# A change to a kernel

A Trainium2 kernel in Tile. Each change is traced through the code before it is run; then its result is given, and at the end why.

## The inputs

From the reference program:

~~~python
D_MODEL = 2048
BATCH = 1
SEQ = 256
DEPTH = 1
N_MIXERS = 2
N_HEADS = 16
HEAD_DIM = D_MODEL // N_HEADS
MOBA_BLOCK = 256
MOBA_TOPK = 3
Q_CHUNK = 64
CONV_WIDTH = 31
N_GROUPS = 4
EXPERTS_PER_GROUP = 8
TOP_K_EXPERTS = 2
D_EXPERT = D_MODEL // 4
LN_EPS = 1e-5
NEG_INF = -1e30
DEEPNORM_ALPHA = (2.0 * DEPTH) ** 0.25
DEEPNORM_BETA = (8.0 * DEPTH) ** -0.25
N_ATTN_LAYERS = (DEPTH + N_MIXERS - 1) // N_MIXERS
N_CONV_LAYERS = DEPTH // N_MIXERS
kernel_name = "hybrid_moba_conformer_hmoe_deepnorm"
_drawn_inputs = setup_inputs
def setup_inputs(seed: int = 0) -> dict:
    key = jax.random.key(seed)
    ks = jax.random.split(key, 24)
    D, F, G, E = D_MODEL, D_EXPERT, N_GROUPS, EXPERTS_PER_GROUP
    f32 = jnp.float32
    nrm = lambda k, shape, s: jax.random.normal(k, shape, f32) * s
    ones_n = lambda k, shape: 1.0 + 0.02 * jax.random.normal(k, shape, f32)
    qkv_scale = jnp.concatenate([jnp.ones((2 * D,), f32), jnp.full((D,), DEEPNORM_BETA, f32)])
    return {
        "x": jax.random.normal(ks[0], (BATCH, SEQ, D), f32),
        "attn_w_qkv": nrm(ks[1], (N_ATTN_LAYERS, D, 3 * D), D ** -0.5) * qkv_scale,
        "attn_w_o": nrm(ks[2], (N_ATTN_LAYERS, D, D), DEEPNORM_BETA * D ** -0.5),
        "conv_w_pw1": nrm(ks[3], (N_CONV_LAYERS, D, 2 * D), D ** -0.5),
        "conv_b_pw1": nrm(ks[4], (N_CONV_LAYERS, 2 * D), 0.02),
        "conv_w_dw": nrm(ks[5], (N_CONV_LAYERS, CONV_WIDTH, D), CONV_WIDTH ** -0.5),
        "conv_b_dw": nrm(ks[6], (N_CONV_LAYERS, D), 0.02),
        "conv_ln_g": ones_n(ks[7], (N_CONV_LAYERS, D)),
        "conv_ln_b": nrm(ks[8], (N_CONV_LAYERS, D), 0.02),
        "conv_w_pw2": nrm(ks[9], (N_CONV_LAYERS, D, D), DEEPNORM_BETA * D ** -0.5),
        "mix_ln_g": ones_n(ks[10], (DEPTH, D)),
        "mix_ln_b": nrm(ks[11], (DEPTH, D), 0.02),
        "moe_w_grp": nrm(ks[12], (DEPTH, D, G), D ** -0.5),
        "moe_b_grp": nrm(ks[13], (DEPTH, G), 0.01),
        "moe_w_rt": nrm(ks[14], (DEPTH, D, G, E), D ** -0.5),
        "moe_b_rt": nrm(ks[15], (DEPTH, G, E), 0.01),
        "moe_w_gate": nrm(ks[16], (DEPTH, G, E, D, F), D ** -0.5),
        "moe_w_up": nrm(ks[17], (DEPTH, G, E, D, F), D ** -0.5),
        "moe_w_down": nrm(ks[18], (DEPTH, G, E, F, D), DEEPNORM_BETA * F ** -0.5),
        "ffn_ln_g": ones_n(ks[19], (DEPTH, D)),
        "ffn_ln_b": nrm(ks[20], (DEPTH, D), 0.02),
    }
def setup_inputs(seed=0):
    import zlib
    import numpy as np
    out = dict(_drawn_inputs(seed))
    spreads = {}
    factors = {'moe_b_grp': 25.932, 'moe_b_rt': 29.125, 'ffn_ln_g': 8.497, 'ffn_ln_b': 8.367}
    for name, (base, spread) in spreads.items():
        noise = np.random.default_rng([zlib.crc32(name.encode()), seed]).standard_normal(out[name].shape)
        drawn = base * np.exp(spread * noise) if base else spread * noise
        out[name] = __import__('jax').numpy.asarray(drawn.astype(out[name].dtype))
    for name, factor in factors.items():
        out[name] = (out[name] * factor).astype(out[name].dtype)
    return out
~~~

## The kernel

This version passes the check below.

~~~python
from contextlib import ExitStack
import concourse.bass as bass
import concourse.tile as tile
from concourse import mybir
from concourse._compat import with_exitstack
from concourse.masks import make_identity
F32 = mybir.dt.float32
F32R = mybir.dt.float32r
BF16 = mybir.dt.bfloat16
I32 = mybir.dt.int32
AF = mybir.ActivationFunctionType
ALU = mybir.AluOpType
AX = mybir.AxisListType
P = 128
D = 2048
NT = 2
NCH = D // P
GRP = 4
EPG = 8
NE = GRP * EPG
NR = GRP + NE
NQ = NE // 4
CAP = 64
FURTHER_AT = 2
LAST_POOL = ((0, 2, 3), (0, 2))
ALPHA = 2.0 ** 0.25
EPS = 1e-5
SCALE = P ** -0.5
S_X, S_XH, S_XL, S_OH, S_OL, S_QK, S_WS = (0, 1), (2, 3), (4, 5), (6, 7), (8, 9), (10, 11), (12, 13, 14)
S_TMP, S_V, S_RING = 15, 23, tuple(range(16, 23))
S_XNH, S_XNL, S_XG, S_O2, S_YS = S_XH, S_XL, S_OH, 12, 14
S_RING2_EARLY, S_RING2_LATE = (10, 11, 23), (8, 9, 13, 15)
class Rot:
    def __init__(self, items):
        self.items, self.n = list(items), 0
    def __call__(self):
        self.n += 1
        return self.items[(self.n - 1) % len(self.items)]
@with_exitstack
def hybrid_kernel(ctx: ExitStack, tc: tile.TileContext, x, w_qkv, w_o, ln1_g, ln1_b, w_grp, b_grp,
                  w_rt, b_rt, w_gate, w_up, w_down, ln2_g, ln2_b, out):
    nc = tc.nc
    cst = ctx.enter_context(tc.tile_pool(name="cst", bufs=1))
    big = ctx.enter_context(tc.tile_pool(name="big", bufs=1))
    sm = ctx.enter_context(tc.tile_pool(name="sm", bufs=2))
    pp = ctx.enter_context(tc.tile_pool(name="pp", bufs=1, space=bass.MemoryType.PSUM))
    def slot(i, shape, name, dt=F32):
        return big.tile(shape, dt, name=name, tag=f"s{i}")
    def bank(i, shape, name, dt=F32):
        return pp.tile(shape, dt, name=name, tag=f"b{i}")
    x_v = x[0].rearrange("(tt p) d -> tt p d", p=P)
    xs = [slot(S_X[tt], [P, D], f"xs{tt}") for tt in range(NT)]
    ring1 = Rot(S_RING)
    def load_x(j):
        for tt in range(NT):
            nc.sync.dma_start(out=xs[tt][:, j * 512:(j + 1) * 512], in_=x_v[tt][:, j * 512:(j + 1) * 512])
    def load_w(w, j, col, width, name, pieces=1):
        nch = D // width
        t = slot(ring1(), [P, nch, width], name)
        src = w[0].rearrange("(j c p) n -> j p c n", c=nch, p=P)[j]
        step = nch // pieces
        for i in range(pieces):
            nc.sync.dma_start(out=t[:, i * step:(i + 1) * step], in_=src[:, i * step:(i + 1) * step, col:col + width])
        return t
    first = []
    for j in range(4):
        load_x(j)
        first.append(load_w(w_qkv, j, 0, 512, f"wfirst{j}", pieces=4 if j == 0 else 1))
    ident = cst.tile([P, P], F32, name="ident")
    make_identity(nc, ident)
    tmp = slot(S_TMP, [P, D], "tmp")
    dist = tmp[:, 0:384]
    wr = tmp[:, 384:960].rearrange("p (c r) -> p c r", c=NCH)
    gw = tmp[:, 960:1536].rearrange("p (c r) -> p c r", c=NCH)
    ones = tmp[:, 1536:1664]
    brow = tmp[0:1, 1664:1664 + NR]
    gbs = tmp[:, 1728:1728 + 2 * NR].rearrange("p (i r) -> p i r", i=2)
    gbn = tmp[:, 1856:1856 + 2 * NCH].rearrange("p (i c) -> p i c", i=2)
    dist_i = sm.tile([P, 384], I32, name="dist_i", tag="pr")
    nc.gpsimd.iota(dist_i[:, 0:128], pattern=[[1, 128]], base=0, channel_multiplier=-1)
    nc.gpsimd.iota(dist_i[:, 128:384], pattern=[[1, 256]], base=-128, channel_multiplier=-1)
    nc.gpsimd.tensor_copy(dist, dist_i)
    nc.gpsimd.affine_select(out=dist[:, 0:128], in_=dist[:, 0:128], pattern=[[-1, 128]],
                            compare_op=ALU.is_ge, fill=-1e31, base=0, channel_multiplier=1)
    nc.gpsimd.affine_select(out=dist[:, 128:384], in_=dist[:, 128:384], pattern=[[-1, 256]],
                            compare_op=ALU.is_ge, fill=-1e31, base=128, channel_multiplier=1)
    zero = tmp[:, 1920:2048].bitcast(BF16)
    nc.vector.memset(tmp[:, 1920:2048], 0.0)
    def keep_warm(n, b):
        t = bank(b, [P, 256], f"idle{b}")
        for i in range(n):
            ins = nc.tensor.matmul(t, zero[:, 0:P], zero, start=i == 0, stop=i == n - 1)
        return ins
    keep_warm(18, 0)
    warm = cst.tile([P, 1], F32, name="warm")
    nc.scalar.activation(warm, tmp[:, 1920:1921], AF.Exp)
    xh = [slot(s, [P, 8, 256], f"xh{i}", F32R) for i, s in enumerate(S_XH)]
    xl = [slot(s, [P, 8, 256], f"xl{i}", F32R) for i, s in enumerate(S_XL)]
    tb = Rot([4, 5, 6, 7])
    for c2 in range(NCH // 2):
        pt = bank(tb(), [P, 2, 256], f"xt{c2}")
        for cc in range(2):
            for tt in range(NT):
                c = 2 * c2 + cc
                nc.tensor.transpose(pt[:, cc, tt * P:(tt + 1) * P], xs[tt][:, c * P:(c + 1) * P], ident)
        i, k = divmod(2 * c2, 8)
        nc.scalar.copy(xh[i][:, k:k + 2, :], pt)
        nc.vector.tensor_sub(xl[i][:, k:k + 2, :], pt, xh[i][:, k:k + 2, :].bitcast(F32))
    ws = Rot(S_WS)
    def split_w(wt, half, name, pieces=1):
        nch, width = wt.shape[1:]
        t = slot(ws(), [P, 2, nch // 2, width], name, F32R)
        src = wt[:, half * nch // 2:(half + 1) * nch // 2, :]
        for i in range(pieces):
            c = slice(i * nch // 2 // pieces, (i + 1) * nch // 2 // pieces)
            nc.scalar.copy(t[:, 0, c], src[:, c])
            nc.vector.tensor_sub(t[:, 1, c], src[:, c], t[:, 0, c].bitcast(F32))
        return t
    accb = Rot([0, 1, 2, 3])
    oth = [slot(s, [P, 8, 256], f"oth{i}", F32R) for i, s in enumerate(S_OH)]
    otl = [slot(s, [P, 8, 256], f"otl{i}", F32R) for i, s in enumerate(S_OL)]
    vall = slot(S_V, [P, 2, 2, 512], "v")
    def mm3(dst, ah, al, bh, bl, start, stop, **kw):
        nc.tensor.matmul(dst, ah, bh, start=start, stop=False, **kw)
        nc.tensor.matmul(dst, ah, bl, start=False, stop=False, **kw)
        nc.tensor.matmul(dst, al, bh, start=False, stop=stop, **kw)
    def project(g):
        qk = slot(S_QK[g % 2], [P, 2, 4, 256], f"qk{g}")
        v = vall[:, g % 2]
        for part in range(3):
            ps = [bank(accb(), [P, 512], f"pj{g}_{part}_{i}") for i in range(2)]
            for j in range(4):
                wt = first[j] if g == 0 and part == 0 else load_w(w_qkv, j, part * D + g * 512, 512, f"w{g}_{part}_{j}")
                for half in range(2):
                    w2 = split_w(wt, half, f"ws{g}_{part}_{j}_{half}", 2 if g == part == j == 0 else 1)
                    for cc in range(2):
                        c = 4 * j + 2 * half + cc
                        i, k = divmod(c, 8)
                        st, sp = c == 0, c == NCH - 1
                        if part < 2:
                            for hh in range(4):
                                w = w2[:, :, cc, hh * P:(hh + 1) * P]
                                mm3(ps[hh // 2][:, (hh % 2) * 256:(hh % 2 + 1) * 256], w[:, 0], w[:, 1], xh[i][:, k, :],
                                    xl[i][:, k, :], st and hh % 2 == 0, sp and hh % 2 == 1, skip_group_check=True)
                        else:
                            for tt in range(NT):
                                t = slice(tt * P, (tt + 1) * P)
                                mm3(ps[tt], xh[i][:, k, t], xl[i][:, k, t], w2[:, 0, cc, :], w2[:, 1, cc, :], st, sp)
            for i in range(2):
                if part == 0:
                    nc.vector.tensor_scalar_mul(qk[:, 0, 2 * i:2 * i + 2, :].rearrange("p a b -> p (a b)"), ps[i], SCALE)
                elif part == 1:
                    nc.scalar.copy(qk[:, 1, 2 * i:2 * i + 2, :].rearrange("p a b -> p (a b)"), ps[i])
                else:
                    nc.scalar.copy(v[:, i, :], ps[i])
        return qk, v
    sb = Rot([4, 5])
    parts = (slice(0, 128), slice(128, 384))
    def head(g, hh, qk, v):
        h = 4 * g + hh
        s = bank(sb(), [P, 384], f"s{h}")
        nc.tensor.matmul(s[:, 0:128], qk[:, 0, hh, 0:128], qk[:, 1, hh, 0:128], start=True, stop=True)
        nc.tensor.matmul(s[:, 128:384], qk[:, 0, hh, 128:256], qk[:, 1, hh, :], start=True, stop=True)
        pr = sm.tile([P, 384], F32, name=f"pr{h}", tag="pr")
        nc.vector.scalar_tensor_tensor(pr, dist, 2.0 ** (-(h + 1) / 2.0), s, op0=ALU.mult, op1=ALU.add)
        st = sm.tile([P, 3, 2], F32, name=f"st{h}", tag="st")
        for tt in range(NT):
            nc.vector.tensor_reduce(st[:, 0, tt:tt + 1], pr[:, parts[tt]], axis=AX.X, op=ALU.max, negate=True)
            nc.scalar.activation(pr[:, parts[tt]], pr[:, parts[tt]], AF.Exp, bias=st[:, 0, tt:tt + 1],
                                 accum_out=st[:, 1, tt:tt + 1])
        nc.vector.reciprocal(st[:, 2], st[:, 1])
        for tt in range(NT):
            nc.vector.tensor_scalar_mul(pr[:, parts[tt]], pr[:, parts[tt]], st[:, 2, tt:tt + 1])
        pt = bank(6, [P, 384], f"pt{h}")
        for i in range(3):
            nc.tensor.transpose(pt[:, i * P:(i + 1) * P], pr[:, i * P:(i + 1) * P], ident)
        ptv = sm.tile([P, 384], F32, name=f"ptv{h}", tag="ptv")
        nc.scalar.copy(ptv, pt)
        o = bank(7, [P, 256], f"o{h}")
        nc.tensor.matmul(o, v[:, 0, hh * P:(hh + 1) * P], ptv[:, 0:256], start=True, stop=False)
        nc.tensor.matmul(o[:, 128:256], v[:, 1, hh * P:(hh + 1) * P], ptv[:, 256:384], start=False, stop=True)
        i, k = divmod(h, 8)
        nc.scalar.copy(oth[i][:, k, :], o)
        nc.vector.tensor_sub(otl[i][:, k, :], o, oth[i][:, k, :].bitcast(F32))
        return st
    for g in range(4):
        qk, v = project(g)
        for hh in range(4):
            last_st = head(g, hh, qk, v)
        if g == 0:
            nc.sync.dma_start(out=wr[:, :, 0:GRP], in_=w_grp[0].rearrange("(c p) g -> p c g", p=P))
            nc.sync.dma_start(out=wr[:, :, GRP:NR], in_=w_rt[0].rearrange("(c p) g e -> p c (g e)", p=P))
            gb16 = cst.tile([NCH, 4, P], F32, name="gb16")
            gbp = cst.tile([P, 2, 4, 4], F32, name="gbp")
            for i, vec in enumerate((ln1_g, ln1_b, ln2_g, ln2_b)):
                nc.sync.dma_start(out=gb16[:, i, :], in_=vec[0].rearrange("(c p) -> c p", p=P))
                if i < 2:
                    nc.sync.dma_start(out=gbp[:, i], in_=vec[0].rearrange("(n p c) -> p n c", n=4, c=4))
            nc.sync.dma_start(out=brow[:, 0:GRP], in_=b_grp)
            nc.sync.dma_start(out=brow[:, GRP:NR], in_=b_rt.rearrange("l g e -> l (g e)"))
            nc.gpsimd.memset(ones, 1.0)
            ones_b = cst.tile([P, P], BF16, name="ones_b")
            nc.gpsimd.memset(ones_b, 1.0)
            tri_b = cst.tile([P, P], BF16, name="tri_b")
            nc.gpsimd.memset(tri_b, 1.0)
            nc.gpsimd.affine_select(out=tri_b, in_=tri_b, pattern=[[1, P]], compare_op=ALU.is_gt, fill=0.0,
                                    base=0, channel_multiplier=-1)
            iota_i = sm.tile([P, CAP + NE], I32, name="iota_i", tag="pr")
            nc.gpsimd.iota(iota_i[:, 0:CAP], pattern=[[1, CAP]], base=1, channel_multiplier=0)
            nc.gpsimd.iota(iota_i[:, CAP:], pattern=[[-1, NE]], base=NE, channel_multiplier=0)
            iotas = cst.tile([P, CAP + NE], F32, name="iotas")
            nc.gpsimd.tensor_copy(iotas, iota_i)
            iota1, desc32 = iotas[:, 0:CAP], iotas[:, CAP:]
            before = cst.tile([P, EPG, EPG], F32, name="before")
            nc.gpsimd.memset(before, 0.0)
            for i in range(1, EPG):
                nc.gpsimd.memset(before[:, i, 0:i], 1.0)
            eps_t = cst.tile([P, 1], F32, name="eps_t")
            nc.gpsimd.memset(eps_t, EPS)
        if g == 1:
            gbt = bank(6, [P, 2, NCH], "gbt")
            for i in range(2):
                nc.tensor.transpose(gbt[:, i, :], gb16[:, i, :], ident[:NCH, :NCH])
            nc.vector.tensor_copy(gbn, gbt)
            nc.gpsimd.tensor_mul(gw, wr, gbn[:, 0, :].unsqueeze(2).to_broadcast([P, NCH, NR]))
            nc.gpsimd.tensor_mul(wr, wr, gbn[:, 1, :].unsqueeze(2).to_broadcast([P, NCH, NR]))
            nc.vector.tensor_reduce(gbs[:, 0, :], gw.rearrange("p c e -> p e c"), axis=AX.X, op=ALU.add)
            nc.vector.tensor_reduce(gbs[:, 1, :], wr.rearrange("p c e -> p e c"), axis=AX.X, op=ALU.add)
            gb_ps = bank(7, [P, 2, NR], "gb_ps")
            nc.tensor.matmul(gb_ps[:, 0, :], ones, gbs[:, 0, :], start=True, stop=True)
            nc.tensor.matmul(gb_ps[:, 1, :], ones, gbs[:, 1, :], start=True, stop=False)
            nc.tensor.matmul(gb_ps[:, 1, :], ones[0:1, :], brow, start=False, stop=True)
            gb_bc = cst.tile([P, 2, NR], F32, name="gb_bc")
            nc.vector.tensor_copy(gb_bc, gb_ps)
    nc.scalar.activation(warm, last_st[:, 1, 0:1], AF.Sqrt)
    lps = bank(6, [P, NT, NR], "lps")
    blocks = [(0, 512), (512, 512), (1024, 512), (1536, 256), (1792, 256)]
    stats = cst.tile([P, NT, len(blocks), 6], F32, name="stats")
    tb = Rot([4, 5])
    for n, (col, width) in enumerate(blocks):
        ps = [bank(accb(), [P, 512], f"wo{n}_{i}") for i in range(2)]
        nch = D // width
        for j in range(NCH // nch):
            wt = load_w(w_o, j, col, width, f"wow{n}_{j}")
            for half in range(2):
                w2 = split_w(wt, half, f"wos{n}_{j}_{half}")
                for tt in range(NT):
                    t = slice(tt * P, (tt + 1) * P)
                    for cc in range(nch // 2):
                        c = nch * j + nch // 2 * half + cc
                        i, k = divmod(c, 8)
                        mm3(ps[tt][:, 0:width], oth[i][:, k, t], otl[i][:, k, t], w2[:, 0, cc, :], w2[:, 1, cc, :],
                            c == 0, c == NCH - 1)
        cs = slice(col, col + width)
        for tt in range(NT):
            nc.vector.scalar_tensor_tensor(xs[tt][:, cs], xs[tt][:, cs], ALPHA, ps[tt][:, 0:width], op0=ALU.mult, op1=ALU.add)
        for c in range(col // P, (col + width) // P, 2):
            pt = bank(tb(), [P, 2, 256], f"rt{c}")
            for cc in range(2):
                for tt in range(NT):
                    nc.tensor.transpose(pt[:, cc, tt * P:(tt + 1) * P], xs[tt][:, (c + cc) * P:(c + cc + 1) * P], ident)
            rt = sm.tile([P, 2, 256], F32, name=f"rts{c}", tag="ptv")
            nc.scalar.copy(rt, pt)
            for cc in range(2):
                for tt in range(NT):
                    nc.tensor.matmul(lps[:, tt, :], rt[:, cc, tt * P:(tt + 1) * P], gw[:, c + cc, :],
                                     start=c + cc == 0 and tt == 0, stop=c + cc == NCH - 1 and tt == 1, skip_group_check=True)
        for tt in range(NT):
            nc.vector.bn_stats(stats[:, tt, n, :], xs[tt][:, cs])
    def t2(name, *shape, dt=F32):
        return cst.tile([P, NT, *shape], dt, name=name)
    mv, rstd, nmr, negmu = t2("mv", 2), t2("rstd"), t2("nmr"), t2("negmu")
    for tt in range(NT):
        nc.vector.bn_aggr(mv[:, tt, :], stats[:, tt].rearrange("p n s -> p (n s)"))
    nc.scalar.activation(rstd, mv[:, :, 1], AF.Sqrt, bias=eps_t)
    nc.vector.tensor_scalar_mul(negmu, mv[:, :, 0], -1.0)
    nc.vector.reciprocal(rstd, rstd)
    nc.vector.tensor_mul(nmr, negmu, rstd)
    keep_warm(34, 0)
    xnh = [slot(s, [P, 4, 4, P], f"xnh{tt}", F32R) for tt, s in enumerate(S_XNH)]
    xnl = [slot(s, [P, 4, 4, P], f"xnl{tt}", F32R) for tt, s in enumerate(S_XNL)]
    def normalise(n, eng):
        cs = slice(n * 512, (n + 1) * 512)
        for tt in range(NT):
            nc.scalar.activation(xs[tt][:, cs], xs[tt][:, cs], AF.Identity, scale=rstd[:, tt:tt + 1], bias=nmr[:, tt:tt + 1])
            src = xs[tt][:, cs].rearrange("p (a c) -> p c a", c=4)
            nc.scalar.copy(xnh[tt][:, n], src)
            eng.tensor_sub(xnl[tt][:, n], src, xnh[tt][:, n].bitcast(F32))
    normalise(0, nc.gpsimd)
    def bc(a, *shape):
        while len(a.shape) < len(shape) + 2:
            a = a.unsqueeze(len(a.shape))
        return a.to_broadcast([P, NT, *shape])
    lg = t2("lg", NR)
    for tt in range(NT):
        nc.vector.scalar_tensor_tensor(lg[:, tt], gb_bc[:, 0], negmu[:, tt:tt + 1], lps[:, tt], op0=ALU.mult, op1=ALU.add)
        nc.vector.scalar_tensor_tensor(lg[:, tt], lg[:, tt], rstd[:, tt:tt + 1], gb_bc[:, 1], op0=ALU.mult, op1=ALU.add)
    lgg = lg[:, :, 0:GRP]
    lge = lg[:, :, GRP:NR].rearrange("p t (g e) -> p t g e", g=GRP)
    gm, tg, mx, ohg = t2("gm"), t2("tg", GRP), t2("mx"), t2("ohg", GRP)
    nc.vector.tensor_reduce(gm, lgg, axis=AX.X, op=ALU.max)
    nc.vector.tensor_tensor(tg, lgg, bc(gm, GRP), op=ALU.is_equal)
    nc.vector.tensor_mul(tg, tg, desc32[:, 0:GRP].unsqueeze(1).to_broadcast([P, NT, GRP]))
    nc.vector.tensor_reduce(mx, tg, axis=AX.X, op=ALU.max)
    nc.vector.tensor_tensor(ohg, tg, bc(mx, GRP), op=ALU.is_equal)
    le, rk8, sel8 = t2("le", EPG), t2("rk8", EPG), t2("sel8", EPG)
    pick = sm.tile([P, NT, GRP, EPG], F32, name="pick", tag="pr")
    nc.vector.tensor_mul(pick, lge, bc(ohg, GRP, EPG))
    nc.vector.tensor_reduce(le, pick.rearrange("p t g e -> p t e g"), axis=AX.X, op=ALU.add)
    ge = sm.tile([P, 2, NT, EPG, EPG], F32, name="ge", tag="pr")
    gt, eq = ge[:, 0], ge[:, 1]
    vj = le.unsqueeze(2).to_broadcast([P, NT, EPG, EPG])
    vi = bc(le, EPG, EPG)
    nc.vector.tensor_tensor(eq, vj, vi, op=ALU.is_equal)
    nc.vector.tensor_tensor(gt, vj, vi, op=ALU.is_gt)
    nc.vector.tensor_mul(eq, eq, before.unsqueeze(1).to_broadcast([P, NT, EPG, EPG]))
    nc.vector.tensor_add(gt, gt, eq)
    nc.vector.tensor_reduce(rk8, gt, axis=AX.X, op=ALU.add)
    nc.vector.tensor_scalar(sel8, rk8, 2.0, None, op0=ALU.is_lt)
    sel = t2("sel", GRP, EPG, dt=BF16)
    nc.vector.tensor_mul(sel, bc(ohg, GRP, EPG), sel8.unsqueeze(2).to_broadcast([P, NT, GRP, EPG]))
    selv = sel.rearrange("p t g e -> p t (g e)")
    rps = bank(7, [P, NT + 1, NE], "rps")
    nc.tensor.matmul(rps[:, 0, :], tri_b, selv[:, 0, :], start=True, stop=True)
    nc.tensor.matmul(rps[:, 1, :], ones_b, selv[:, 0, :], start=True, stop=False)
    nc.tensor.matmul(rps[:, 1, :], tri_b, selv[:, 1, :], start=False, stop=True)
    rank1 = t2("rank1", NE)
    nc.vector.scalar_tensor_tensor(rank1, rps[:, 0:NT], 1.0, selv, op0=ALU.add, op1=ALU.mult)
    o2all = slot(S_O2, [P, 2, NT, 4, 2, CAP], "o2all", F32R)
    def onehots(q):
        o2 = o2all[:, q % 2]
        for dup in range(2):
            for tt in range(NT):
                nc.vector.tensor_tensor(o2[:, tt, :, dup], iota1.unsqueeze(1).to_broadcast([P, 4, CAP]),
                                        rank1[:, tt, 4 * q:4 * q + 4].unsqueeze(2).to_broadcast([P, 4, CAP]), op=ALU.is_equal)
        return o2
    wg_v = w_gate[0].rearrange("g e (j p c) f -> (g e) j p c f", j=4, c=4)
    wu_v = w_up[0].rearrange("g e (j p c) f -> (g e) j p c f", j=4, c=4)
    wd_v = w_down[0].rearrange("g e (k p) d -> (g e) k p d", p=P)
    wdc_v = w_down[0].rearrange("g e (k p) d -> (g e) p k d", p=P)
    gub, gab, cob, alt = Rot([0, 1]), Rot([4, 5]), Rot([6, 7]), Rot([0, 1])
    n_wo = sum(NCH * w // D for _, w in blocks)
    done = (48 + n_wo) % len(S_RING)
    ring2 = Rot(S_RING2_EARLY + S_RING[done:] + S_RING[:done] + S_RING2_LATE)
    def load(src, name, ring=None):
        t = slot((ring or ring2)(), list(src.shape), name)
        nc.sync.dma_start(out=t, in_=src)
        return t
    def gather(j, xg, o2, ne, name):
        for c2 in range(2 * j, 2 * j + 2):
            pg = bank(gab(), [P, 2, ne, CAP], f"pg{name}_{c2}")
            for cc in range(2):
                n, c = divmod(2 * c2 + cc, 4)
                for tt in range(NT):
                    rhs = o2[:, tt, 0:ne, 0, :]
                    nc.tensor.matmul(pg[:, cc], xnh[tt][:, n, c, :], rhs, start=tt == 0, stop=False)
                    nc.tensor.matmul(pg[:, cc], xnl[tt][:, n, c, :], rhs, start=False, stop=tt == 1)
            for cc in range(2):
                n, c = divmod(2 * c2 + cc, 4)
                g_, b_ = gbp[:, 0, n, c:c + 1], gbp[:, 1, n, c:c + 1]
                if alt():
                    nc.vector.tensor_scalar(xg(n, c), pg[:, cc], g_, b_, op0=ALU.mult, op1=ALU.add)
                else:
                    nc.scalar.activation(xg(n, c), pg[:, cc], AF.Identity, scale=g_, bias=b_)
    def slots_of(e, ei, o2, gates):
        m = bank(gab(), [P, 512], f"m{e}")
        dup = [o2[:, tt, ei].rearrange("p a s -> p (a s)").bitcast(F32) for tt in range(NT)]
        for tt in range(NT):
            nc.tensor.transpose(m[:, tt * P:(tt + 1) * P], dup[tt], ident)
        for tt in range(NT):
            nc.tensor.matmul(m[:, 256:257], dup[tt], gates[:, tt], start=tt == 0, stop=tt == 1)
        ot = sm.tile([P, 256], F32R, name=f"ot{e}", tag="pr")
        gs = sm.tile([P, 1], F32, name=f"gs{e}", tag="gs")
        nc.scalar.copy(ot, m[:, 0:256])
        nc.vector.tensor_copy(gs, m[:, 256:257])
        return ot, gs
    def gate_up(e, j, gu, xg, srcs, ring=None, loaded=None):
        wg, wu = loaded or [load(srcs[i][j], f"w{e}_{i}_{j}", ring) for i in range(2)]
        for c in range(4):
            st, sp = j == 0 and c == 0, j == 3 and c == 3
            nc.tensor.matmul(gu[0:CAP], xg(j, c), wg[:, c, :], start=st, stop=sp, skip_group_check=True)
            ins = nc.tensor.matmul(gu[CAP:P], xg(j, c), wu[:, c, :], start=st, stop=sp, skip_group_check=True)
        return ins
    def hidden(e, gu, gs):
        hs = sm.tile([P, 512], F32, name=f"hs{e}", tag="ptv")
        nc.scalar.activation(hs[CAP:P], gu[0:CAP], AF.Silu)
        nc.vector.scalar_tensor_tensor(hs[CAP:P], hs[CAP:P], gs[CAP:P], gu[CAP:P], op0=ALU.mult, op1=ALU.mult)
        hp = bank(gab(), [P, 4, CAP], f"hp{e}")
        for k in range(4):
            nc.tensor.transpose(hp[:, k, :], hs[CAP:P, k * P:(k + 1) * P], ident[CAP:P, CAP:P])
        ht = sm.tile([P, 4, CAP], F32, name=f"ht{e}", tag="ht")
        nc.scalar.copy(ht, hp)
        return ht
    def add_rows(e, ot, yh, yl, half, col, width, banks=cob):
        lo = CAP * half
        for tt in range(NT):
            cb = bank(banks(), [P, 512], f"cb{e}_{col}_{tt}")
            lhs = ot[lo:lo + CAP, tt * P:(tt + 1) * P]
            nc.tensor.matmul(cb[:, 0:width], lhs, yh[lo:lo + CAP], start=True, stop=False)
            nc.tensor.matmul(cb[:, 0:width], lhs, yl[lo:lo + CAP], start=False, stop=True)
            nc.vector.tensor_add(xs[tt][:, col:col + width], xs[tt][:, col:col + width], cb[:, 0:width])
    def down(e, ht, ot, srcs, ring=None):
        y = [bank(2 + i, [P, 512], f"y{e}_{i}") for i in range(2)]
        for k in range(4):
            wd = load(srcs[2][k], f"wd{e}_{k}", ring)
            for n in (0, 2, 1, 3):
                lo = CAP * (n // 2)
                nc.tensor.matmul(y[n % 2][lo:lo + CAP], ht[:, k, :], wd[:, n * 512:(n + 1) * 512],
                                 start=k == 0, stop=k == 3, skip_group_check=True)
        ys = slot(S_YS, [P, 2, 2, 512], f"ys{e}", F32R)
        for i in range(2):
            nc.scalar.copy(ys[:, 0, i], y[i])
            nc.vector.tensor_sub(ys[:, 1, i], y[i], ys[:, 0, i].bitcast(F32))
        for n in (0, 2, 1, 3):
            add_rows(e, ot, ys[:, 0, n % 2], ys[:, 1, n % 2], n // 2, n * 512, 512)
    def rows_of(vec, n, b, name):
        t = bank(b, [P, 512], name)
        for i in range(4):
            c = 4 * n + i
            nc.tensor.matmul(t[:, i * P:(i + 1) * P], ident[0:NCH, c:c + 1].to_broadcast([NCH, P]), gb16[:, vec, :],
                             start=True, stop=True)
        return t
    def new_xg(q):
        t = [slot(s, [P, 8, 4, CAP], f"xg{q}_{i}") for i, s in enumerate(S_XG)]
        return t, lambda n, c: t[n // 2][:, 4 * (n % 2) + c]
    o2 = onehots(0)
    xgt, xg_all = new_xg(0)
    gu0 = bank(gub(), [P, 512], "gu0")
    for j in range(4):
        if j:
            normalise(j, nc.gpsimd if j == 1 else nc.vector)
        gather(j, xg_all, o2, 4, 0)
        last_mm = gate_up(0, j, gu0, lambda n, c: xg_all(n, c)[:, 0], (wg_v[0], wu_v[0], wd_v[0]))
    le0, eg, es, den = t2("le0", EPG), t2("eg", GRP), t2("es"), t2("den")
    nc.vector.tensor_reduce(mx, le, axis=AX.X, op=ALU.max)
    nc.vector.tensor_sub(le0, le, bc(mx, EPG))
    nc.vector.tensor_sub(eg, lgg, bc(gm, GRP))
    nc.scalar.activation(le0, le0, AF.Exp)
    nc.scalar.activation(eg, eg, AF.Exp)
    nc.vector.tensor_mul(le0, le0, sel8)
    nc.vector.tensor_reduce(es, le0, axis=AX.X, op=ALU.add)
    nc.vector.tensor_reduce(den, eg, axis=AX.X, op=ALU.add)
    nc.vector.tensor_mul(den, den, es)
    nc.vector.reciprocal(den, den)
    nc.vector.tensor_mul(le0, le0, bc(den, EPG))
    gate = t2("gate", GRP, EPG)
    nc.vector.tensor_mul(gate, bc(ohg, GRP, EPG), le0.unsqueeze(2).to_broadcast([P, NT, GRP, EPG]))
    gatef = gate.rearrange("p t g e -> p t (g e)")
    with tc.issue_after(last_mm.ins):
        for n in range(4):
            cs = slice(n * 512, (n + 1) * 512)
            g_ = rows_of(0, n, cob(), f"g1_{n}")
            b_ = rows_of(1, n, cob(), f"b1_{n}")
            for tt in range(NT):
                nc.vector.scalar_tensor_tensor(xs[tt][:, cs], xs[tt][:, cs], ALPHA, g_, op0=ALU.mult, op1=ALU.mult)
                nc.vector.scalar_tensor_tensor(xs[tt][:, cs], b_, ALPHA, xs[tt][:, cs], op0=ALU.mult, op1=ALU.add)
    for tt in range(NT):
        nc.tensor.matmul(rps[:, 2, :], ones_b, selv[:, tt, :], start=tt == 0, stop=tt == 1)
    left = cst.tile([P, NE], F32, name="left")
    more = cst.tile([P, NE], F32, name="more")
    passes = cst.tile([P, 1], F32, name="passes")
    passes_i = cst.tile([P, 1], I32, name="passes_i")
    rank2 = t2("rank2", NE)
    nc.vector.tensor_scalar_add(left, rps[:, 2, :], -float(CAP))
    nc.vector.tensor_scalar(more, left, 0.0, None, op0=ALU.is_gt)
    for i in range(1, NT * P // CAP - 1):
        nc.vector.scalar_tensor_tensor(more, left, float(i * CAP), more, op0=ALU.is_gt, op1=ALU.add)
    nc.vector.tensor_reduce(passes, more, axis=AX.X, op=ALU.add)
    nc.vector.tensor_copy(passes_i, passes)
    nc.vector.tensor_scalar_add(rank2, rank1, -float(CAP))
    def further_passes(free):
        ring = Rot(free[1:])
        n_pass = nc.values_load(passes_i[0:1, 0:1], min_val=0, max_val=8,
                                skip_runtime_bounds_check_because="512 choices in passes of 64 leave at most 7")
        with tc.For_i(0, n_pass, 1, iteration_sync="staggered"):
            pk = sm.tile([P, 4, NE], F32, name="pk", tag="pr")
            pi = sm.tile([P, 2], F32, name="pi", tag="gs")
            pe = sm.tile([P, 1], I32, name="pe", tag="st")
            nc.vector.scalar_tensor_tensor(pk[:, 0], left, 0.0, desc32, op0=ALU.is_gt, op1=ALU.mult)
            nc.vector.tensor_reduce(pi[:, 0:1], pk[:, 0], axis=AX.X, op=ALU.max)
            nc.vector.tensor_scalar(pk[:, 1], desc32, pi[:, 0:1], None, op0=ALU.is_equal)
            nc.vector.tensor_scalar(pi[:, 1:2], pi[:, 0:1], -1.0, float(NE), op0=ALU.mult, op1=ALU.add)
            nc.vector.tensor_copy(pe, pi[:, 1:2])
            nc.vector.scalar_tensor_tensor(left, pk[:, 1], -float(CAP), left, op0=ALU.mult, op1=ALU.add)
            sg = sm.tile([P, 2, NT], F32, name="sg", tag="st")
            for tt in range(NT):
                nc.vector.tensor_mul(pk[:, 2], rank2[:, tt], pk[:, 1])
                nc.vector.tensor_reduce(sg[:, 0, tt:tt + 1], pk[:, 2], axis=AX.X, op=ALU.add)
                nc.vector.tensor_mul(pk[:, 3], gatef[:, tt], pk[:, 1])
                nc.vector.tensor_reduce(sg[:, 1, tt:tt + 1], pk[:, 3], axis=AX.X, op=ALU.add)
                nc.vector.scalar_tensor_tensor(rank2[:, tt], pk[:, 1], -float(CAP), rank2[:, tt], op0=ALU.mult, op1=ALU.add)
            o2x = o2all[:, NQ % 2]
            for dup in range(2):
                for tt in range(NT):
                    nc.vector.tensor_scalar(o2x[:, tt, 0, dup], iota1, sg[:, 0, tt:tt + 1], None, op0=ALU.is_equal)
            er = nc.sync.value_load(pe[0:1, 0:1], min_val=0, max_val=NE - 1)
            one = bass.ds(er, 1)
            xgx = slot(free[0], [P, 4, 4, CAP], "xgx")
            srcs = ([wg_v[one, j].rearrange("o p c f -> p (o c) f") for j in range(4)],
                    [wu_v[one, j].rearrange("o p c f -> p (o c) f") for j in range(4)],
                    [wd_v[one, k].rearrange("o p d -> p (o d)") for k in range(4)])
            ot, gs = slots_of("x", 0, o2x, sg[:, 1, :].unsqueeze(2))
            gu = bank(gub(), [P, 512], "gux")
            for j in range(4):
                gather(j, lambda n, c: xgx[:, n, c].unsqueeze(1), o2x, 1, "x")
                gate_up("x", j, gu, lambda n, c: xgx[:, n, c], srcs, ring)
            down("x", hidden("x", gu, gs), ot, srcs, ring)
    for e in range(NE):
        q, ei = divmod(e, 4)
        srcs = (wg_v[e], wu_v[e], wd_v[e])
        if e:
            gu0 = bank(gub(), [P, 512], f"gu{e}")
            if e == NE - 2:
                g2, b2 = (slot(ring2(), [P, D], name) for name in ("g2", "b2"))
                ring2 = Rot([ring2() for _ in ring2.items[2:]])
                for n in range(4):
                    for vec, t in ((2, g2), (3, b2)):
                        nc.scalar.copy(t[:, n * 512:(n + 1) * 512], rows_of(vec, n, gab(), f"r2_{n}_{vec}"))
            loaded = [None] * 4
            if e == NE - 1:
                loaded = [[load(srcs[i][j], f"w{e}_{i}_{j}") for i in range(2)] for j in range(4)]
                last_wd = [load(wdc_v[e][:, :, col:col + width], f"wd{e}_{col}") for col, width in blocks]
            for j in range(4):
                if e == NE - 1 and j == FURTHER_AT:
                    further_passes([ring2.items[(ring2.n - 13 + i) % len(ring2.items)] for i in range(1, 2 * j)])
                gate_up(e, j, gu0, lambda n, c: xg_all(n, c)[:, ei], srcs, loaded=loaded[j])
        ot, gs = slots_of(e, ei, o2, gatef[:, :, e:e + 1])
        ht = hidden(e, gu0, gs)
        if ei == 2 and q + 1 < NQ:
            o2_next = onehots(q + 1)
        if ei == 3 and q + 1 < NQ:
            o2 = o2_next
            xgt, xg_all = new_xg(q + 1)
            for j in range(4):
                gather(j, xg_all, o2, 4, q + 1)
        if e < NE - 1:
            down(e, ht, ot, srcs)
    out_v = out[0].rearrange("(tt p) d -> tt p d", p=P)
    stats2, mv2, rstd2, nmr2 = stats, mv, rstd, nmr
    yb, last_cob = Rot([2, 3]), Rot([6, 7, 0, 1])
    for n, (col, width) in enumerate(blocks):
        wd = last_wd[n]
        y = bank(yb(), [P, 512], f"y{e}_{n}")
        for k in range(4):
            lo = CAP * (k % 2)
            nc.tensor.matmul(y[lo:lo + CAP, 0:width], ht[:, k, :], wd[:, k, :], start=k < 2, stop=k >= 2, skip_group_check=True)
        ys = slot((S_YS, S_XNH[0])[n % 2], [P, 2, 512], f"ys{e}_{n}", F32R)
        nc.scalar.copy(ys[:, 0, 0:width], y[:, 0:width])
        nc.vector.tensor_sub(ys[:, 1, 0:width], y[:, 0:width], ys[:, 0, 0:width].bitcast(F32))
        cs = slice(col, col + width)
        for tt in range(NT):
            cb = bank(last_cob(), [P, 512], f"cb{e}_{col}_{tt}")
            lhs = ot[:, tt * P:(tt + 1) * P]
            nc.tensor.matmul(cb[:, 0:width], lhs, ys[:, 0, 0:width], start=True, stop=False)
            nc.tensor.matmul(cb[:, 0:width], lhs, ys[:, 1, 0:width], start=False, stop=True)
            nc.vector.tensor_add(xs[tt][:, cs], xs[tt][:, cs], cb[:, 0:width])
            nc.vector.bn_stats(stats2[:, tt, n, :], xs[tt][:, cs])
        if n == 0:
            nc.scalar.activation(warm, ht[:, 0, 0:1], AF.Sqrt, scale=0.0)
    for tt in range(NT):
        nc.vector.bn_aggr(mv2[:, tt, :], stats2[:, tt].rearrange("p n s -> p (n s)"))
        nc.scalar.activation(rstd2[:, tt:tt + 1], mv2[:, tt, 1:2], AF.Sqrt, bias=eps_t)
        nc.vector.reciprocal(rstd2[:, tt:tt + 1], rstd2[:, tt:tt + 1])
        nc.vector.scalar_tensor_tensor(nmr2[:, tt:tt + 1], mv2[:, tt, 0:1], -1.0, rstd2[:, tt:tt + 1], op0=ALU.mult, op1=ALU.mult)
        for n in range(4):
            cs = slice(n * 512, (n + 1) * 512)
            if n in LAST_POOL[tt]:
                nc.scalar.activation(xs[tt][:, cs], xs[tt][:, cs], AF.Identity, scale=rstd2[:, tt:tt + 1], bias=nmr2[:, tt:tt + 1])
                nc.gpsimd.tensor_mul(xs[tt][:, cs], xs[tt][:, cs], g2[:, cs])
                nc.vector.tensor_add(xs[tt][:, cs], xs[tt][:, cs], b2[:, cs])
            else:
                nc.vector.scalar_tensor_tensor(xs[tt][:, cs], xs[tt][:, cs], mv2[:, tt, 0:1], g2[:, cs],
                                               op0=ALU.subtract, op1=ALU.mult)
                nc.vector.scalar_tensor_tensor(xs[tt][:, cs], xs[tt][:, cs], rstd2[:, tt:tt + 1], b2[:, cs],
                                               op0=ALU.mult, op1=ALU.add)
            nc.sync.dma_start(out=out_v[tt][:, cs], in_=xs[tt][:, cs])
_INS = ['x', 'attn_w_qkv', 'attn_w_o', 'mix_ln_g', 'mix_ln_b', 'moe_w_grp', 'moe_b_grp', 'moe_w_rt', 'moe_b_rt',
        'moe_w_gate', 'moe_w_up', 'moe_w_down', 'ffn_ln_g', 'ffn_ln_b']
_OUTS = [((1, 256, 2048), 'float32')]
def kernel(**inputs):
    import numpy as _np
    import concourse.bacc as _bacc
    import concourse.tile as _tile
    from concourse import mybir as _mybir
    from concourse.bass_utils import run_bass_kernel_spmd as _run
    nc = _bacc.Bacc("TRN2", target_bir_lowering=False, num_devices=1)
    arrays, args = {}, []
    for name in _INS:
        a = _np.ascontiguousarray(inputs[name])
        arrays[f"in_{name}_dram"] = a
        args.append(nc.dram_tensor(f"in_{name}_dram", a.shape, _mybir.dt.from_np(a.dtype), kind="ExternalInput").ap())
    for i, (shape, dtype) in enumerate(_OUTS):
        dt = _mybir.dt.from_np(_np.dtype(dtype))
        args.append(nc.dram_tensor(f"out_{i}_dram", shape, dt, kind="ExternalOutput").ap())
    with _tile.TileContext(nc) as tc:
        hybrid_kernel(tc, *args)
    r = _run(nc, [arrays], core_ids=[0])
    got = tuple(r.results[0][f"out_{i}_dram"] for i in range(len(_OUTS)))
    return got[0]
~~~

## The check

Each version is built for the chip and then run in the instruction-level simulator with its race detector on. The run must end, and the outputs must be finite and agree with the reference within bounds. A version can fail by a data race, a semaphore race, a deadlock, NaN or inf, wrong values, a read of memory that it has not written, or a refusal by the build. The simulator fills memory that was never written with NaN and refuses most reads of bytes that still belong to an earlier tile. Tile gives a tile its slot at its first write; tiles of one tag take their slots in the order in which the code first writes them, while other ready work may be reordered; a deadlock over slots is found when the kernel is built.

## Change 1, to the kernel above

~~~diff
--- before.py
+++ after.py
@@ -22,6 +22,7 @@
 NQ = NE // 4
 CAP = 64
 FURTHER_AT = 2
+WARM2 = 12
 LAST_POOL = ((0, 2, 3), (0, 2))
 ALPHA = 2.0 ** 0.25
 EPS = 1e-5
@@ -536,7 +537,9 @@
         if e < NE - 1:
             down(e, ht, ot, srcs)
     out_v = out[0].rearrange("(tt p) d -> tt p d", p=P)
-    stats2, mv2, rstd2, nmr2 = stats, mv, rstd, nmr
+    mv2, rstd2, nmr2 = mv, rstd, nmr
+    stats2, sums = stats.rearrange("p t n s -> p t (n s)")[:, :, 0:21].rearrange("p t (n s) -> p t n s", s=3), t2("sums", 3)
+    keep_warm(WARM2, 0)
     yb, last_cob = Rot([2, 3]), Rot([6, 7, 0, 1])
     for n, (col, width) in enumerate(blocks):
         wd = last_wd[n]
@@ -553,9 +556,17 @@
             lhs = ot[:, tt * P:(tt + 1) * P]
             nc.tensor.matmul(cb[:, 0:width], lhs, ys[:, 0, 0:width], start=True, stop=False)
             nc.tensor.matmul(cb[:, 0:width], lhs, ys[:, 1, 0:width], start=False, stop=True)
-            nc.vector.tensor_add(xs[tt][:, cs], xs[tt][:, cs], cb[:, 0:width])
-            nc.vector.bn_stats(stats2[:, tt, n, :], xs[tt][:, cs])
+            if n < 3:
+                nc.vector.scalar_tensor_tensor(xs[tt][:, cs], cb[:, 0:width], 1.0, xs[tt][:, cs], op0=ALU.mult, op1=ALU.add,
+                                               accum_out=sums[:, tt, n:n + 1])
+                nc.vector.tensor_scalar_mul(stats2[:, tt, n, 1:2], sums[:, tt, n:n + 1], 1.0 / width)
+                nc.scalar.activation(cb[:, 0:width], xs[tt][:, cs], AF.Square, scale=-1.0, bias=stats2[:, tt, n, 1:2],
+                                     accum_out=stats2[:, tt, n, 2:3])
+            else:
+                nc.vector.tensor_add(xs[tt][:, cs], xs[tt][:, cs], cb[:, 0:width])
+                nc.vector.bn_stats(stats2[:, tt, 2 * n - 3:2 * n - 1].rearrange("p a s -> p (a s)"), xs[tt][:, cs])
         if n == 0:
+            nc.gpsimd.memset(stats2[:, :, 0:3, 0], float(width))
             nc.scalar.activation(warm, ht[:, 0, 0:1], AF.Sqrt, scale=0.0)
     for tt in range(NT):
         nc.vector.bn_aggr(mv2[:, tt, :], stats2[:, tt].rearrange("p n s -> p (n s)"))
~~~

### Trace

1. The diff, hunk by hunk.
 - Hunk 1 adds the constant `WARM2 = 12`.
 - Hunk 2 replaces the alias `stats2 = stats` by a view of the first 21 of 30 floats per `tt`, shaped [P, 2, 7, 3]. It adds the cst tile `sums` [P, 2, 3] and calls `keep_warm(WARM2, 0)`, which touches PSUM tag `b0` and the operand `zero`.
 - Hunk 3 changes blocks n = 0, 1, 2 to an add with `accum_out`, a scaled mean and a `Square` written into `cb`. Blocks 3 and 4 keep `bn_stats` at new offsets.
 - Hunk 3 also adds a GpSimd memset of three count columns at n = 0.

2. The `stats2` indices. Each block n < 3 owns triple n. For n = 3 the slice `2 * n - 3:2 * n - 1` is 3:5, and for n = 4 it is 5:7. Each of those holds two triples, which is the six values of one `bn_stats`. Triples 0 to 6 are therefore all covered, 21 floats. `stats` holds 5 * 6 = 30 floats per `tt`, so the view stays inside the tile. The index arithmetic closes.

3. Who writes each triple before `bn_aggr` reads it?
 - Column 1 comes from `tensor_scalar_mul(stats2[:, tt, n, 1:2], sums..., 1.0 / width)`.
 - Column 2 comes from the `Square` accumulation.
 - Column 0 comes from `memset(stats2[:, :, 0:3, 0], float(width))`, executed at n = 0 with width 512. Blocks 0, 1 and 2 are all 512 wide.
 - The counts total 3 * 512 + 2 * 256 = 2048, with each `bn_stats` splitting its 256 between two triples.
 - Whether the third entry is variance or count times variance decides whether an undivided sum of squares is right. The Trainium skill does not say, so this stays open. A sum of squared deviations is what a count-weighted triple would hold.

4. Operands of the new instructions. `scalar_tensor_tensor(xs, cb, 1.0, xs, ..., accum_out=sums)` reads one PSUM tensor and one SBUF tensor, within the Trainium skill's PSUM rule of at most one PSUM tensor input for VectorE. `activation(cb, xs, AF.Square, scale=-1.0, bias=mean)` writes fp32 into PSUM, which ScalarE may do for a 4-byte dtype, and computes (mean - x) squared. The memset is on SBUF, which GpSimd may write. Dependencies on `cb`, `sums` and `stats2` pass through tiles, so semaphores are generated. No fault appears here.

5. Space. `sums` is 24 bytes, padded to 32. The 24 `big` slots take 196608 bytes.
 - The cst tiles add up, with 32-byte padding, to about 6560 before the change and 6592 after it.
 - The sm pool takes 3072 (`pr`) + 64 (`st`) + 4096 (`ptv`) + 64 (`gs`) + 2048 (`ht`) = 9344.
 - The total is 212544, against about 212,800. It fits with about 300 bytes over.

6. The operand of `keep_warm`. The matmul is `nc.tensor.matmul(t, zero[:, 0:P], zero, ...)`, and `zero = tmp[:, 1920:2048].bitcast(BF16)`. `tmp = slot(S_TMP, [P, D], "tmp")` with `S_TMP = 15`, so it is the tile of tag `s15` in a pool with `bufs=1`. The passing code calls `keep_warm(18, 0)` near the start and `keep_warm(34, 0)` before the first `normalise`. Neither `zero` nor `tmp` is rebound later. Is slot 15 still `tmp` at the end of the kernel?

7. Reuse of slot 15. `S_RING2_LATE = (8, 9, 13, 15)`, and `ring2` is `S_RING2_EARLY` (3 slots), the seven ring slots rotated, then the late four: 14 entries, with 15 last. Counting the loads:
 - Expert 0's `gate_up` makes two loads for each of four j, numbers 1 to 8.
 - Its `down` makes four, numbers 9 to 12.
 - Expert 1's `gate_up` at j = 0 makes `w1_0_0` as number 13 in slot 13, and `w1_1_0` as number 14 in slot 15.

 So `w1_1_0` is the next tile of tag `s15` after `tmp`. Load 28, in expert 2's gate and up loads (25 to 32), is the one after that.

8. What `w1_1_0` waits for. With one slot in the tag, its first write, the `dma_start(out=t, in_=src)`, needs `tmp` released. The release of `tmp` depends on all of its accessors. Before the change the last ones were the router matmuls on `gw` and `keep_warm(34, 0)`, all ahead of the experts. After the change the last accessors are the twelve matmuls of `keep_warm(WARM2, 0)`, placed after the whole expert loop.

9. Could those twelve matmuls be scheduled early, before expert 1, since they are otherwise independent? They write `t = bank(0, [P, 256], "idle0")`, tag `b0`, also one slot, and tiles of one tag are first written in code order. `gub = Rot([0, 1])` gives expert 0 bank 0, expert 1 bank 1, expert 2 bank 0, and so on: expert 30 takes bank 0, expert 31 bank 1 and `gux` bank 0. The new `idle0` tile therefore comes after `gu2`, `gu4`, ..., `gu30` and `gux` in tag `b0`. It cannot be hoisted above them.

10. The cycle.
 - `idle0` (late) needs `gu2` finished and released.
 - `gu2` accumulates over all of expert 2's gate and up weights, among them load 28 in slot 15.
 - Load 28 needs slot 15 freed by `w1_1_0`, the tile before it in the tag.
 - `w1_1_0` needs `tmp` released.
 - `tmp` is released only after `idle0`'s matmuls have read `zero`.

 Every edge is a slot or data dependency, and none rests on the scheduler's choice among ready work. The cycle holds on every schedule.

11. Could it show up instead as a read of another tile's bytes? That would need slot 15 to be handed over before the late read. The release waits for every accessor of `tmp`, the late ones included, so the handover does not happen first. The failure comes in slot allocation at build time, ahead of any simulated value.

12. The remaining place, the end of the kernel. The memset at n = 0 and the first `Square` write different columns. The later blocks write triples 1 and 2 in columns 1 and 2, and `sums` columns are written before they are read. Nothing there would come earlier than step 10.

13. Weighing. The open statistics format from step 3 is only a possible wrong value and would need the program to run. The slot cycle of step 10 is certain and is met while the kernel is built: `keep_warm` reads a tile whose only slot the weight ring has to take from load 14 onwards. The forecast is a deadlock over slots.

Verdict before the run: it deadlocks (chance of passing: 3 in 100).

### Result

The version deadlocked.

~~~text
DeadlockException: Deadlock detected!
Tile w1_1_0_4128 (needed by I-4129, InstDMACopy from kernel.py::348) is waiting for a slot of tag 's15' of pool 'big' (bufs=1); all of that tag's slots are held by tmp_93.
Tile w2_0_1_4269 (needed by I-4270, InstDMACopy from kernel.py::348) is waiting for a slot of tag 's13' of pool 'big' (bufs=1); all of that tag's slots are held by w1_0_0_4126.
Tile w2_0_2_4281 (needed by I-4282, InstDMACopy from kernel.py::348) is waiting for a slot of tag 's10' of pool 'big' (bufs=1); all of that tag's slots are held by w1_0_1_4138.
Tile w2_1_2_4283 (needed by I-4284, InstDMACopy from kernel.py::348) is waiting for a slot of tag 's11' of pool 'big' (bufs=1); all of that tag's slots are held by w1_1_1_4140.
Tile w2_0_3_4293 (needed by I-4294, InstDMACopy from kernel.py::348) is waiting for a slot of tag 's23' of pool 'big' (bufs=1); all of that tag's slots are held by w1_0_2_4150.
Tile w2_1_3_4295 (needed by I-4296, InstDMACopy from kernel.py::348) is waiting for a slot of tag 's17' of pool 'big' (bufs=1); all of that tag's slots are held by w1_1_2_4152.
Tile wd2_0_4330 (needed by I-4331, InstDMACopy from kernel.py::348) is waiting for a slot of tag 's18' of pool 'big' (bufs=1); all of that tag's slots are held by w1_0_3_4162.
Tile wd2_1_4336 (needed by I-4337, InstDMACopy from kernel.py::348) is waiting for a slot of tag 's19' of pool 'big' (bufs=1); all of that tag's slots are held by w1_1_3_4164.
Tile wd2_2_4342 (needed by I-4343, InstDMACopy from kernel.py::348) is waiting for a slot of tag 's20' of pool 'big' (bufs=1); all of that tag's slots are held by wd1_0_4195.
Tile wd2_3_4348 (needed by I-4349, InstDMACopy from kernel.py::348) is waiting for a slot of tag 's21' of pool 'big' (bufs=1); all of that tag's slots are held by wd1_1_4201.
Tile pg1_0_4461 (needed by I-4462, InstMatmult from kernel.py::357) is waiting for a slot of tag 'b4' of pool 'pp' (bufs=1); all of that tag's slots are held by m3_4440.
[cut]
~~~

## Trying a fix

Step 10 found it: `w1_1_0_4128` waits for tag `s15`, held by `tmp_93`, because the late `keep_warm(WARM2, 0)` reads `zero` inside `tmp`. The late warm-up needs a bf16 operand outside the ring; cst `ones_b` serves, while a 512-byte copy exceeds step 5's spare of about 300 bytes.

~~~diff
--- before.py
+++ after.py
@@ -23,5 +23,5 @@
 CAP = 64
 FURTHER_AT = 2
-WARM2 = 12
+WARM2 = 24
 LAST_POOL = ((0, 2, 3), (0, 2))
 ALPHA = 2.0 ** 0.25
@@ -88,8 +88,8 @@
     zero = tmp[:, 1920:2048].bitcast(BF16)
     nc.vector.memset(tmp[:, 1920:2048], 0.0)
-    def keep_warm(n, b):
-        t = bank(b, [P, 256], f"idle{b}")
+    def keep_warm(n, b, src=zero):
+        t = bank(b, [P, src.shape[1]], f"idle{b}")
         for i in range(n):
-            ins = nc.tensor.matmul(t, zero[:, 0:P], zero, start=i == 0, stop=i == n - 1)
+            ins = nc.tensor.matmul(t, src[:, 0:P], src[:, :], start=i == 0, stop=i == n - 1)
         return ins
     keep_warm(18, 0)
@@ -540,5 +540,5 @@
     mv2, rstd2, nmr2 = mv, rstd, nmr
     stats2, sums = stats.rearrange("p t n s -> p t (n s)")[:, :, 0:21].rearrange("p t (n s) -> p t n s", s=3), t2("sums", 3)
-    keep_warm(WARM2, 0)
+    keep_warm(WARM2, 0, ones_b)
     yb, last_cob = Rot([2, 3]), Rot([6, 7, 0, 1])
     for n, (col, width) in enumerate(blocks):
~~~

The last accessors of `tmp` again precede the experts, so load 14 can take slot 15. `ones_b` is written in group 0, stays in cst and adds no bytes; 24 matmuls of 128 columns equal 12 of 256, and their finite sums are never read. The hidden risk is the new statistics: the third entry of a triple, and the overwrite behaviour of `accum_out` on `scalar_tensor_tensor`, have not yet run. That risk looks moderate to small. Chance of passing: 86 in 100.

The patched version passed the check.

The run confirms that passing `ones_b` to the late call removes the deadlock, and that the statistics lines kept from the change stay within the check's bounds; the patched version was not run on a chip. It cures the fault and gives up the zero operand and one warm-up of 12 wide matmuls for 24 of half the width. A separate 256-byte zero tile in `cst` would also fit the spare bytes, about 300. No run tested the larger `WARM2` alone.

## Why change 1 failed

The deciding rule is that a tag with one slot passes to its next tile only after the last accessor of the tile that holds it. It comes from `bufs=1` in the code and from the message.

Before the change `keep_warm(34, 0)` was the last read of `zero`. It stands ahead of the experts, so `tmp` was free before the weight ring reached slot 15.

On a chip. The build stops while the instructions are being ordered, so no program exists and nothing reaches a chip.

The trace in hindsight. Steps 7 to 10 decided it and hold. The recount agrees on 12 loads for expert 0, load 28 in slot 15, and 212544 bytes against about 212,800.

Step 3 left open whether the third entry of a triple is an undivided sum of squares. The patched version keeps the statistics lines and the 21-float layout unchanged, so its pass settles that doubt for the check. Step 9's order for tag `b0` rests on the stated first-write rule, and the printed part of the message does not name `idle0`.

To carry over. When a change adds a late read through a helper's captured view, find the tile behind that view, and check whether a ring later takes the same single-slot tag. Then check whether anything, such as the reader's own output tag, keeps it behind work that needs that ring.
